# Ordering of the Activation and DVE reads of shared PSUM banks in the SSD phase

A Trainium2 kernel in raw Bass, reviewed for correctness before it was run.

## The reference

~~~python
import math
import jax
import jax.numpy as jnp
from jax import lax
import numpy as np
D_MODEL = 1024
BATCH = 1
SEQ = 1024
DEPTH = 1
DEC_BATCH = 8
DEC_SEQ = 8
PAST_LEN = 1024
PAGE_SIZE = 128
SB_HEADS = 8
SB_HEAD_DIM = 64
SB_WIDTH = SB_HEADS * SB_HEAD_DIM
Q_BLOCK = 128
SB_BIAS_INIT = -6.0
SSM_INNER = D_MODEL
SSM_HEAD_DIM = 64
SSM_HEADS = SSM_INNER // SSM_HEAD_DIM
SSM_GROUPS = 2
SSM_STATE = 128
CONV_WIDTH = 4
SSM_CHUNK = 128
CONV_DIM = SSM_INNER + 2 * SSM_GROUPS * SSM_STATE
PEER_HEADS = 8
PEER_KEYS = 128
PEER_EXPERTS = PEER_KEYS * PEER_KEYS
PEER_KEY_DIM = 256
PEER_TOPK = 16
PEER_TOKEN_BLOCK = 128
EPS = 1e-6
IN_SPLIT_SIZES = (SB_WIDTH, SB_WIDTH, SB_WIDTH, SSM_INNER, CONV_DIM, SSM_HEADS, D_MODEL, D_MODEL)
IN_PROJ_COLS = 3 * SB_WIDTH + SSM_INNER + CONV_DIM + SSM_HEADS + 2 * D_MODEL
kernel_name = 'hybrid_stickbreak_ssd_peer_decode_step'
def _split_points(sizes):
    pts, acc = [], 0
    for s in sizes[:-1]:
        acc += s
        pts.append(acc)
    return pts
def rms_norm(x, w):
    xf = x.astype(jnp.float32)
    y = xf * lax.rsqrt(jnp.mean(xf * xf, axis=-1, keepdims=True) + EPS)
    return (y * w.astype(jnp.float32)).astype(x.dtype)
def stick_breaking_block(q, k, v, q_pos, k_pos, sb_bias):
    z = jnp.einsum('bqhd,bkhd->bhqk', q.astype(jnp.float32), k.astype(jnp.float32)) * (SB_HEAD_DIM ** -0.5)
    z = z + sb_bias.astype(jnp.float32)[None, :, None, None]
    mask = k_pos[None, :] < q_pos[:, None]
    log_keep = jnp.where(mask, jax.nn.log_sigmoid(-z), 0.0)
    after = lax.cumsum(log_keep, axis=3, reverse=True) - log_keep
    w = jnp.where(mask, jnp.exp(jax.nn.log_sigmoid(z) + after), 0.0)
    return jnp.einsum('bhqk,bkhd->bqhd', w, v.astype(jnp.float32)).astype(q.dtype)
def stick_breaking(q, k, v, q_offset, k_pos, sb_bias):
    b, tq, h, d = q.shape
    q_pos = q_offset + jnp.arange(tq)
    if tq > Q_BLOCK and tq % Q_BLOCK == 0:
        nb = tq // Q_BLOCK
        qb = q.reshape(b, nb, Q_BLOCK, h, d).transpose(1, 0, 2, 3, 4)
        pb = q_pos.reshape(nb, Q_BLOCK)
        ob = lax.map(lambda a: stick_breaking_block(a[0], k, v, a[1], k_pos, sb_bias), (qb, pb))
        return ob.transpose(1, 0, 2, 3, 4).reshape(b, tq, h, d)
    return stick_breaking_block(q, k, v, q_pos, k_pos, sb_bias)
def causal_conv(xbc, buf, conv_w, conv_b):
    L = xbc.shape[1]
    xp = jnp.concatenate([buf.astype(xbc.dtype), xbc], axis=1)
    y = sum(xp[:, i:i + L] * conv_w[i] for i in range(CONV_WIDTH)) + conv_b
    return jax.nn.silu(y), xp[:, -(CONV_WIDTH - 1):]
def ssd(x, dt, A, Bm, Cm, h0):
    b, L = x.shape[:2]
    G, R, P, N = SSM_GROUPS, SSM_HEADS // SSM_GROUPS, SSM_HEAD_DIM, SSM_STATE
    Q = min(SSM_CHUNK, L)
    pad = (-L) % Q
    if pad:
        pz = lambda a: jnp.pad(a, [(0, 0), (0, pad)] + [(0, 0)] * (a.ndim - 2))
        x, dt, Bm, Cm = pz(x), pz(dt), pz(Bm), pz(Cm)
    nc = (L + pad) // Q
    xs = x.reshape(b, nc, Q, G, R, P).astype(jnp.float32)
    dts = dt.reshape(b, nc, Q, G, R)
    Bs = Bm.reshape(b, nc, Q, G, N).astype(jnp.float32)
    Cs = Cm.reshape(b, nc, Q, G, N).astype(jnp.float32)
    Acs = jnp.cumsum(dts * A.reshape(G, R), axis=2)
    xdt = xs * dts[..., None]
    causal = jnp.tril(jnp.ones((Q, Q), bool))[:, :, None, None]
    seg = Acs[:, :, :, None] - Acs[:, :, None, :]
    decay = jnp.exp(jnp.where(causal, seg, -jnp.inf))
    cb = jnp.einsum('bcign,bcjgn->bcijg', Cs, Bs)
    y_diag = jnp.einsum('bcijg,bcijgr,bcjgrp->bcigrp', cb, decay, xdt)
    decay_end = jnp.exp(Acs[:, :, -1:] - Acs)
    chunk_states = jnp.einsum('bcjgn,bcjgr,bcjgrp->bcgrpn', Bs, decay_end, xdt)
    chunk_decay = jnp.exp(Acs[:, :, -1])
    def step(hc, inp):
        s, dcy = inp
        return hc * dcy[..., None, None] + s, hc
    h_final, h_starts = lax.scan(step, h0.astype(jnp.float32).reshape(b, G, R, P, N),
                                 (chunk_states.transpose(1, 0, 2, 3, 4, 5), chunk_decay.transpose(1, 0, 2, 3)))
    h_starts = h_starts.transpose(1, 0, 2, 3, 4, 5)
    y_off = jnp.einsum('bcign,bcigr,bcgrpn->bcigrp', Cs, jnp.exp(Acs), h_starts)
    y = (y_diag + y_off).reshape(b, nc * Q, SSM_HEADS, P)[:, :L]
    return y, h_final.reshape(b, SSM_HEADS, P, N)
def token_mixer(h, past_k, past_v, conv_buf, ssm_h0, pos_offset, w_in, sb_bias, conv_w, conv_b, dt_bias, a_log,
                d_skip, ssm_norm_w, w_br_attn, w_br_ssm, w_out):
    b, L, _ = h.shape
    proj = h @ w_in
    q, k, v, z, xbc, dt, ga, gs = jnp.split(proj, _split_points(IN_SPLIT_SIZES), axis=-1)
    q = q.reshape(b, L, SB_HEADS, SB_HEAD_DIM)
    k = k.reshape(b, L, SB_HEADS, SB_HEAD_DIM)
    v = v.reshape(b, L, SB_HEADS, SB_HEAD_DIM)
    if past_k is None:
        k_all, v_all = k, v
    else:
        k_all = jnp.concatenate([past_k.astype(k.dtype), k], axis=1)
        v_all = jnp.concatenate([past_v.astype(v.dtype), v], axis=1)
    k_pos = jnp.arange(k_all.shape[1])
    o_attn = stick_breaking(q, k_all, v_all, pos_offset, k_pos, sb_bias).reshape(b, L, SB_WIDTH)
    xbc_act, new_buf = causal_conv(xbc, conv_buf, conv_w, conv_b)
    xs, Bm, Cm = jnp.split(xbc_act, [SSM_INNER, SSM_INNER + SSM_GROUPS * SSM_STATE], axis=-1)
    dtp = jax.nn.softplus(dt.astype(jnp.float32) + dt_bias.astype(jnp.float32))
    A = -jnp.exp(a_log.astype(jnp.float32))
    xh = xs.reshape(b, L, SSM_HEADS, SSM_HEAD_DIM)
    y, h_new = ssd(xh, dtp, A, Bm.reshape(b, L, SSM_GROUPS, SSM_STATE),
                   Cm.reshape(b, L, SSM_GROUPS, SSM_STATE), ssm_h0)
    y = y + d_skip.astype(jnp.float32)[:, None] * xh.astype(jnp.float32)
    y = y.reshape(b, L, SSM_INNER) * jax.nn.silu(z.astype(jnp.float32))
    gsz = SSM_INNER // SSM_GROUPS
    y = rms_norm(y.reshape(b, L, SSM_GROUPS, gsz), ssm_norm_w.reshape(SSM_GROUPS, gsz))
    y = y.reshape(b, L, SSM_INNER).astype(h.dtype)
    merged = jax.nn.sigmoid(ga) * (o_attn @ w_br_attn) + jax.nn.sigmoid(gs) * (y @ w_br_ssm)
    return merged @ w_out, k, v, new_buf, h_new
def peer(h, peer_w_query, peer_keys1, peer_keys2, peer_u, peer_v):
    b, L, D = h.shape
    T = b * L
    nblk = -(-T // PEER_TOKEN_BLOCK)
    xt = jnp.pad(h.reshape(T, D), ((0, nblk * PEER_TOKEN_BLOCK - T), (0, 0)))
    def block(xb):
        qh = (xb @ peer_w_query).reshape(-1, PEER_HEADS, 2, PEER_KEY_DIM // 2).astype(jnp.float32)
        s1 = jnp.einsum('thd,kd->thk', qh[:, :, 0], peer_keys1.astype(jnp.float32))
        s2 = jnp.einsum('thd,kd->thk', qh[:, :, 1], peer_keys2.astype(jnp.float32))
        v1, i1 = lax.top_k(s1, PEER_TOPK)
        v2, i2 = lax.top_k(s2, PEER_TOPK)
        cand = (v1[..., :, None] + v2[..., None, :]).reshape(-1, PEER_HEADS, PEER_TOPK * PEER_TOPK)
        vals, flat = lax.top_k(cand, PEER_TOPK)
        e = (jnp.take_along_axis(i1, flat // PEER_TOPK, axis=-1) * PEER_KEYS
             + jnp.take_along_axis(i2, flat % PEER_TOPK, axis=-1))
        g = jax.nn.softmax(vals, axis=-1)
        act = jax.nn.gelu(jnp.einsum('thkd,td->thk', peer_u[e], xb).astype(jnp.float32))
        return jnp.einsum('thk,thkd->td', (g * act).astype(xb.dtype), peer_v[e])
    out = lax.map(block, xt.reshape(nblk, PEER_TOKEN_BLOCK, D))
    return out.reshape(-1, D)[:T].reshape(b, L, D)
def layer(x, c, past_k, past_v, conv_buf, ssm_h0, pos_offset, norm1_w, norm2_w, w_ada, b_ada, w_in, sb_bias,
          conv_w, conv_b, dt_bias, a_log, d_skip, ssm_norm_w, w_br_attn, w_br_ssm, w_out,
          peer_w_query, peer_keys1, peer_keys2, peer_u, peer_v):
    mod = (jax.nn.silu(c) @ w_ada + b_ada)[:, None, :]
    sh1, sc1, g1, sh2, sc2, g2 = jnp.split(mod, 6, axis=-1)
    h = rms_norm(x, norm1_w) * (1 + sc1) + sh1
    mix, k_new, v_new, buf_new, h_new = token_mixer(h, past_k, past_v, conv_buf, ssm_h0, pos_offset, w_in, sb_bias,
                                                    conv_w, conv_b, dt_bias, a_log, d_skip, ssm_norm_w,
                                                    w_br_attn, w_br_ssm, w_out)
    x = x + g1 * mix
    h = rms_norm(x, norm2_w) * (1 + sc2) + sh2
    x = x + g2 * peer(h, peer_w_query, peer_keys1, peer_keys2, peer_u, peer_v)
    return x, k_new, v_new, buf_new, h_new
def setup_inputs(seed: int = 0) -> dict:
    key = jax.random.key(seed)
    ks = jax.random.split(key, 32)
    f32 = jnp.float32
    def nrm(k, shape, scale):
        return jax.random.normal(k, shape, f32) * scale
    n_pages = PAST_LEN // PAGE_SIZE
    n_used = DEC_BATCH * n_pages
    n_pool = (5 * n_used + 3) // 4
    page_table = jax.random.permutation(ks[0], n_pool)[:n_used].reshape(DEC_BATCH, n_pages).astype(jnp.int32)
    dt0 = jnp.exp(jax.random.uniform(ks[1], (DEPTH, SSM_HEADS), f32, math.log(1e-3), math.log(1e-1)))
    dt_bias = dt0 + jnp.log(-jnp.expm1(-dt0))
    a_log = jnp.log(jax.random.uniform(ks[2], (DEPTH, SSM_HEADS), f32, 1.0, 16.0))
    return {
        'x_prompt': nrm(ks[3], (BATCH, SEQ, D_MODEL), 1.0),
        'x_sample': nrm(ks[4], (DEC_BATCH, DEC_SEQ, D_MODEL), 1.0),
        'cache_k': nrm(ks[5], (DEPTH, n_pool, PAGE_SIZE, SB_HEADS, SB_HEAD_DIM), 1.0),
        'cache_v': nrm(ks[6], (DEPTH, n_pool, PAGE_SIZE, SB_HEADS, SB_HEAD_DIM), 1.0),
        'state_conv': nrm(ks[7], (DEPTH, DEC_BATCH, CONV_WIDTH - 1, CONV_DIM), 1.0),
        'state_ssm': nrm(ks[8], (DEPTH, DEC_BATCH, SSM_HEADS, SSM_HEAD_DIM, SSM_STATE), 0.5),
        'page_table': page_table,
        'c_prompt': nrm(ks[9], (BATCH, D_MODEL), 1.0),
        'c_sample': nrm(ks[10], (DEC_BATCH, D_MODEL), 1.0),
        'norm1_w': 1.0 + nrm(ks[11], (DEPTH, D_MODEL), 0.02),
        'norm2_w': 1.0 + nrm(ks[12], (DEPTH, D_MODEL), 0.02),
        'w_ada': nrm(ks[13], (DEPTH, D_MODEL, 6 * D_MODEL), 0.5 * D_MODEL ** -0.5),
        'b_ada': nrm(ks[14], (DEPTH, 6 * D_MODEL), 0.02),
        'w_in': nrm(ks[15], (DEPTH, D_MODEL, IN_PROJ_COLS), D_MODEL ** -0.5),
        'sb_bias': SB_BIAS_INIT + nrm(ks[29], (DEPTH, SB_HEADS), 0.1),
        'conv_w': nrm(ks[16], (DEPTH, CONV_WIDTH, CONV_DIM), CONV_WIDTH ** -0.5),
        'conv_b': nrm(ks[17], (DEPTH, CONV_DIM), 0.02),
        'dt_bias': dt_bias,
        'a_log': a_log,
        'd_skip': 1.0 + nrm(ks[18], (DEPTH, SSM_HEADS), 0.02),
        'ssm_norm_w': 1.0 + nrm(ks[19], (DEPTH, SSM_INNER), 0.02),
        'w_br_attn': nrm(ks[20], (DEPTH, SB_WIDTH, D_MODEL), SB_WIDTH ** -0.5),
        'w_br_ssm': nrm(ks[21], (DEPTH, SSM_INNER, D_MODEL), SSM_INNER ** -0.5),
        'w_out': nrm(ks[22], (DEPTH, D_MODEL, D_MODEL), D_MODEL ** -0.5),
        'peer_w_query': nrm(ks[23], (DEPTH, D_MODEL, PEER_HEADS * PEER_KEY_DIM), D_MODEL ** -0.5),
        'peer_keys1': nrm(ks[24], (DEPTH, PEER_KEYS, PEER_KEY_DIM // 2), (PEER_KEY_DIM // 2) ** -0.5),
        'peer_keys2': nrm(ks[25], (DEPTH, PEER_KEYS, PEER_KEY_DIM // 2), (PEER_KEY_DIM // 2) ** -0.5),
        'peer_u': nrm(ks[26], (DEPTH, PEER_EXPERTS, D_MODEL), D_MODEL ** -0.5),
        'peer_v': nrm(ks[27], (DEPTH, PEER_EXPERTS, D_MODEL), 0.5),
        'norm_f_w': 1.0 + nrm(ks[28], (D_MODEL,), 0.02),
    }
def reference(x_prompt, x_sample, cache_k, cache_v, state_conv, state_ssm, page_table, c_prompt, c_sample,
              norm1_w, norm2_w, w_ada, b_ada, w_in, sb_bias, conv_w, conv_b, dt_bias, a_log, d_skip, ssm_norm_w,
              w_br_attn, w_br_ssm, w_out, peer_w_query, peer_keys1, peer_keys2, peer_u, peer_v, norm_f_w):
    n_seq, n_pages = page_table.shape
    past_len = n_pages * PAGE_SIZE
    xp, xs = x_prompt, x_sample
    kp_l, vp_l, bp_l, hp_l, ks_l, vs_l, bs_l, hs_l = [], [], [], [], [], [], [], []
    for d in range(DEPTH):
        lw = (norm1_w[d], norm2_w[d], w_ada[d], b_ada[d], w_in[d], sb_bias[d], conv_w[d], conv_b[d], dt_bias[d],
              a_log[d], d_skip[d], ssm_norm_w[d], w_br_attn[d], w_br_ssm[d], w_out[d], peer_w_query[d],
              peer_keys1[d], peer_keys2[d], peer_u[d], peer_v[d])
        buf0 = jnp.zeros((xp.shape[0], CONV_WIDTH - 1, CONV_DIM), xp.dtype)
        h00 = jnp.zeros((xp.shape[0], SSM_HEADS, SSM_HEAD_DIM, SSM_STATE), jnp.float32)
        xp, kp, vp, bp, hp = layer(xp, c_prompt, None, None, buf0, h00, 0, *lw)
        past_k = cache_k[d][page_table].reshape(n_seq, past_len, SB_HEADS, SB_HEAD_DIM)
        past_v = cache_v[d][page_table].reshape(n_seq, past_len, SB_HEADS, SB_HEAD_DIM)
        xs, ksn, vsn, bsn, hsn = layer(xs, c_sample, past_k, past_v, state_conv[d], state_ssm[d], past_len, *lw)
        kp_l.append(kp); vp_l.append(vp); bp_l.append(bp); hp_l.append(hp)
        ks_l.append(ksn); vs_l.append(vsn); bs_l.append(bsn); hs_l.append(hsn)
    y_prompt = rms_norm(xp, norm_f_w)
    y_sample = rms_norm(xs, norm_f_w)
    return (y_prompt, y_sample, jnp.stack(kp_l), jnp.stack(vp_l), jnp.stack(bp_l), jnp.stack(hp_l),
            jnp.stack(ks_l), jnp.stack(vs_l), jnp.stack(bs_l), jnp.stack(hs_l))
_drawn_inputs = setup_inputs
def setup_inputs(seed=0):
    import zlib
    import numpy as np
    out = dict(_drawn_inputs(seed))
    spreads = {}
    factors = {'cache_k': 3.865,
     'cache_v': 3.474,
     'norm2_w': 4.865,
     'sb_bias': 8.0,
     'd_skip': 8.0,
     'ssm_norm_w': 8.0,
     'norm_f_w': 2.744}
    for name, (base, spread) in spreads.items():
        noise = np.random.default_rng([zlib.crc32(name.encode()), seed]).standard_normal(out[name].shape)
        drawn = base * np.exp(spread * noise) if base else spread * noise
        out[name] = jnp.asarray(drawn.astype(out[name].dtype))
    for name, factor in factors.items():
        out[name] = (out[name] * factor).astype(out[name].dtype)
    return out
~~~

## The kernel before

This version failed with a data race:

~~~text
PsumBankConflict: PSUM bank conflict (core 0): Activation READ(bc_ps) and the earlier DVE READ(bc_ps) both use PSUM bank 6, partitions 0-31, and nothing orders them: the earlier instruction is DVE instruction #915 and engine Activation is only synchronized with DVE instructions through #911. Two engines may not access one 2048-byte PSUM bank within the same 32-partition quadrant at the same time, reads included and whether or not their bytes overlap (here partitions 0-127 on DVE and 0-127 on Activation): the bank is one single-ported RAM per partition and the hardware does not arbitrate. On trn2 the NEFF runs to completion and NRT reports TRAINIUM_NC_ERROR_TYPE_PSUM_COLLISION (NRT_EXEC_COMPLETED_WITH_ERR, code 1004), a colliding read can return corrupted data and a colliding Activation or DVE write is mostly dropped; measured for every pairing of a PE write, an Activation read or write and a DVE read or write in one block, clean across quadrants and across banks. Order the two with a semaphore wait, or put them on different banks. (neuron-cc's scheduler fences such pairs, in a pass concourse does not run; Tile serializes the accesses to each PSUM bank.)
Prior Instruction I-10844 : DVE TensorTensor wait:S[bc_done]>=1 out=[dt.float32@cbm_set:[[256, 128], [1, 256]]] in=[dt.float32@bc_ps_set+256:[[512, 128], [1, 256]], dt.float32@const_set+384:[[1100, 128], [0, 2], [1, 128]]] op=AluOpType.mult  update:S[cbm_ready]++1
[cut]
~~~

Parts that the change does not touch are left out, as marked.

~~~python
from contextlib import ExitStack, contextmanager
import numpy as np
import concourse.bass as bass
from concourse import mybir
ALU = mybir.AluOpType
ACT = mybir.ActivationFunctionType
AX = mybir.AxisListType
F32 = mybir.dt.float32
F16 = mybir.dt.float16
I32 = mybir.dt.int32
U32 = mybir.dt.uint32
P = 128
D = 1024
KC = D // P
SEQ = 1024
NSEQ = 8
LS = 8
TS = NSEQ * LS
T = SEQ + TS
SPLITS = ((0, 384), (384, 384), (768, 320))
NS = len(SPLITS)
HEADS, HD = 8, 64
AW = HEADS * HD
SH, SP_ = 16, 64
NG, NST = 2, 128
CW = 4
CONV = D + 2 * NG * NST
PAGE = 128
NPAGE = 8
POOL = 80
EPS = 1e-6
CLAMP = 30.0
TILES = SEQ // P
TP = (TILES + 1) * P
EH, TOPK, NK = 8, 16, 128
GRP = 4
NGRP = NK // GRP
TB = 32
TD = (TILES - 1) * P - TS
NTB = TD // TB
DSPLITS = ((0, TD // 2), (TD // 2, TD // 2))
ND = len(DSPLITS)
FULL = EH * TOPK
NROWS = 2 * FULL
ROW_W = T - TD
SUB = 16
NSUB = P // SUB
LEAD, TURN, TAIL = 8, 28, 8
HALF_TURN = TURN // 2
SWEPT = NK // 2
CH_Q, CH_K, CH_Z, CH_X, CH_G = 0, 4, 8, 16, 28
NCH = 44
RING = 4
MOD_FIRST = 2 * KC
NMOD = 6 * KC
C_ONE, C_NEG, C_NTRI, C_TRI, C_STRICT, C_ID, C_IOTA, C_BTRI, C_BSTRICT, C_SEQ, C_PAIR, C_TOK, C_SIDE = (
    0, 128, 256, 384, 512, 640, 768, 896, 960, 1024, 1032, 1096, 1098)
NCONST = 1100
W_N1, W_N2, W_NF, W_SSM, W_DSKIP, W_BADA, W_SB, W_CB, W_CW, W_DTB, W_AL = (
    0, 8, 16, 24, 32, 40, 88, 96, 108, 156, 172)
NPAR = 188
# ... lines 62 to 103 left out
def build(nc, a):
    with ExitStack() as top:
        taken = []
        def sem(name):
            taken.append(nc.alloc_semaphore(name=name))
            return taken[-1]
        def keep(name, shape, dt=F32):
            return top.enter_context(nc.sbuf_tensor(name, shape, dt))
# ... lines 112 to 123 left out
        with nc.sbuf_tensor("dt_tok", [P, TILES + 1, SH], F32) as s["dt_tok"]:
            with nc.sbuf_tensor("x", [P, KC, T], F32) as s["x"], \
                    nc.sbuf_tensor("squares", [P, KC, T], F32) as s["y"]:
                ada_phase(nc, a, s, sem)
            with nc.sbuf_tensor("v_tok", [P, TILES + 1, AW], F32) as s["v_tok"]:
# ... lines 129 to 133 left out
            with nc.sbuf_tensor("y", [P, KC, T], F32) as s["y"]:
                ssd_phase(nc, a, s, sem)
                with nc.sbuf_tensor("x_again", [P, KC, T], F32) as s["x"]:
# ... lines 137 to 139 left out
        a["sc"] = nc.dram_tensor("tmp_sc", (TILES + 1, P, 2 * EH, NK), F32, kind="Internal").ap()
        a["g"] = nc.dram_tensor("tmp_g", (NK, P, TD), F32, kind="Internal").ap()
        a["g_rows"] = nc.dram_tensor("tmp_g_rows", (NK, P, ROW_W), F32, kind="Internal").ap()
        s["row_v"], s["row_g"] = keep("row_v", [P, NROWS], U32), keep("row_g", [P, NROWS], U32)
        s["row_gate"] = keep("row_gate", [P, NROWS])
        with nc.sbuf_tensor("h_parts", [P, 2, KC, T], F16) as s["h16"], \
                nc.sbuf_tensor("u_chunks", [P, 4, KC, P], F32) as s["u"], \
                nc.sbuf_tensor("u_parts", [P, 2, 4, KC, P], F16) as s["u16"]:
# ... lines 148 to 214 left out
class Sweep:
    STEP = 8
    def __init__(self, nc, ctx, sem, name, a, s, first, count, ring, spare, step=STEP, also=()):
# ... lines 218 to 220 left out
        own = ctx.enter_context(nc.sbuf_tensor(name + "_sweep", [P, fresh, KC * P], F32)) if fresh else None
# ... lines 222 to 237 left out
class Scales:
    ROWS, N = 32, 3
    def __init__(self, nc, sb, sem, s, psum):
# ... lines 241 to 246 left out
        self.value = sb("scales", [P, 2 * self.N])
        self.found, self.turned, self.powered, self.spread, self.ready = (
            sem("tops_found"), sem("tops_turned"), sem("powered"), sem("scales_spread"), sem("scales_ready"))
    def turn(self, pe, c):
# ... lines 251 to 253 left out
    def spread_out(self, pe, c):
        pe.wait_ge(self.powered, c + 1)
        pe.matmul(self.ps[:, P:P + 2 * self.N], self.s["const"][0:self.ROWS, C_ONE:C_ONE + P],
                  self.diag[:, :, :], start=True, stop=True).then_inc(self.spread, 1)
    def powers(self, dve, link, c):
        dve.wait_ge(self.turned, c + 1)
# ... lines 260 to 269 left out
    POWERS_LINKS = 5
    def take(self, dve, link, c):
        dve.wait_ge(self.spread, c + 1)
        link(dve.tensor_copy(self.value[:, :], self.ps[:, P:P + 2 * self.N]))
def triple(pe, bank, left, right, first, last):
# ... lines 275 to 288 left out
def ada_phase(nc, a, s, sem):
    N = 1 + NSEQ
    GROUP = 4
    GROUPS = MOD_FIRST // GROUP
    with ExitStack() as ctx:
        ring = ctx.enter_context(nc.sbuf_tensor("ada_ring", [P, MOD_FIRST, KC, P], F32))
        cond = ctx.enter_context(nc.sbuf_tensor("cond", [P, KC, N], F32))
        rows = ctx.enter_context(nc.sbuf_tensor("mod_rows", [N, MOD_FIRST, P], F32))
        cond_act = s["cond_act"]
        mod_ps = ctx.enter_context(nc.psum_tensor("mod_ps", [N, GROUPS, 512], F32))
        turn_ps = ctx.enter_context(nc.psum_tensor("mod_turned", [P, MOD_FIRST, N], F32))
        sum_ps = ctx.enter_context(nc.psum_tensor("sum_ps", [P, NS, 512], F32))
# ... lines 301 to 363 left out
def project_phase(nc, a, s, sem):
    TURNS = NCH // RING
    with ExitStack() as ctx:
        def sb(name, shape):
            return ctx.enter_context(nc.sbuf_tensor(name, shape, F32))
        ring = sb("in_ring", [P, RING, KC, P])
        w16 = ctx.enter_context(nc.sbuf_tensor("in_parts", [P, 2, RING, KC, P], F16))
        h16 = ctx.enter_context(nc.sbuf_tensor("h_parts_in", [P, 2, KC, T], F16))
# ... lines 372 to 382 left out
        ps = ctx.enter_context(nc.psum_tensor("in_ps", [P, 2 * NS, 512], F32))
        ps_v = ctx.enter_context(nc.psum_tensor("v_ps", [P, 512], F32))
        ps_dt = ctx.enter_context(nc.psum_tensor("dt_ps", [P, 512], F32))
# ... lines 386 to 399 left out
        scales = Scales(nc, lambda n, shape, dt=F32: ctx.enter_context(nc.sbuf_tensor(n + "_in", shape, dt)),
                        lambda n: sem(n + "_in"), s, ps_dt)
        S_H, S_W = 0, 1
# ... lines 403 to 405 left out
        with nc.Block() as block:
# ... lines 407 to 538 left out
            def _(dve):
# ... lines 540 to 626 left out
                PER = 1 + 1 + Scales.POWERS_LINKS + 2
# ... lines 628 to 647 left out
STEPS = [(sp, kb, max(0, kb - 4 * sp) * P) for sp in range(2) for kb in range(4 * sp + 3, -1, -1)]
NSTEP = len(STEPS)
HALF = SEQ // 2
def attend_phase(nc, a, s, sem):
    with ExitStack() as ctx:
        def sb(name, shape):
            return ctx.enter_context(nc.sbuf_tensor(name, shape, F32))
# ... lines 655 to 663 left out
        NC_ = AW // P
        pages = ctx.enter_context(nc.sbuf_tensor("pages", [1, NSEQ * NPAGE], I32))
# ... lines 666 to 669 left out
        ROWS = 2 * LS
        SKEW = P + ROWS
# ... lines 672 to 686 left out
        zs = ctx.enter_context(nc.psum_tensor("z_ps", [P, 4, 512], F32))
        os_ = ctx.enter_context(nc.psum_tensor("o_ps", [P, 512], F32))
        zp = ctx.enter_context(nc.psum_tensor("zp_ps", [P, NPAGE * PAGE], F32))
        op = ctx.enter_context(nc.psum_tensor("op_ps", [P, 512], F32))
# ... lines 691 to 717 left out
        NDIAG = sum(kb >= 4 * sp for sp, kb, _ in STEPS)
        diag_no = {n: sum(kb >= 4 * sp for sp, kb, _ in STEPS[:n]) for n in range(NSTEP)}
        NLATER = sum(kb > 0 for _, kb, _ in STEPS)
        later_no = {n: sum(kb > 0 for _, kb, _ in STEPS[:n]) for n in range(NSTEP)}
        SLOTS = dict(scores=0, keep=5, turn=7, clamp=9, log=10, soften=11, later=12, sums=15, weights=17,
                     values=18, kept=23)
        SLOTS_OF_FIRST = dict(scores=5, keep=9, turn=10, clamp=11, log=13, soften=14, later=15, sums=17,
# ... lines 725 to 1173 left out
def ssd_phase(nc, a, s, sem):
    with ExitStack() as ctx:
        def sb(name, shape):
            return ctx.enter_context(nc.sbuf_tensor(name, shape, F32))
        def ps(name, cols):
            return ctx.enter_context(nc.psum_tensor(name, [P, cols], F32))
        NX = CONV // P
        PER_G = SH // NG
# ... lines 1182 to 1199 left out
        PART = SH // 4
        xc_in, zc_in = [sem(f"ssd_x_in{r}") for r in range(3)], [sem(f"ssd_z_in{r}") for r in range(2)]
        dta_done, spread, xt_done, bc_done = sem("dta_done"), sem("spread"), sem("xt_done"), sem("bc_done")
        xdt_ready, cbm_ready, seg_part, st_taken = (
            sem("xdt_ready"), sem("cbm_ready"), sem("seg_part"), sem("state_taken"))
        grown, seg_exp, tail_in, y_done, st_done, taken = (
            sem("grown"), sem("seg_exp"), sem("tail_in"), sem("y_done"), sem("st_done"), sem("ssd_taken"))
        b_ready, acs_done, dta_ready = sem("b_ready"), sem("acs_done"), sem("dta_ready")
        dt_act = sem("dt_act")
        chain = sem("ssd_chain")
# ... lines 1210 to 1218 left out
        HALF_RING = RING // 2
# ... lines 1220 to 1227 left out
        with nc.Block() as block:
# ... lines 1229 to 1268 left out
            def _(pe):
# ... lines 1270 to 1278 left out
                def both(c, n):
                    if c >= 1:
                        pe.wait_ge(b_ready, c)
                        pe.wait_ge(cbm_ready, c)
                    for g in range(NG):
                        b, ct = xc[:, c % 3, KC + g, 0:n], xc[:, c % 3, KC + NG + g, 0:n]
                        pe.transpose(bc_ps[0:n, g * NST:(g + 1) * NST], b, ident)
                        mm = pe.matmul(bc_ps[0:n, 256 + g * P:256 + g * P + n], b, ct, start=True, stop=True)
                    mm.then_inc(bc_done, 1)
                def spread_out(c, n, k):
                    turn = c * 4 + k
                    if turn >= 2:
                        pe.wait_ge(grown, turn - 1)
                        pe.wait_ge(seg_part, turn - 1)
                    for m in range(PART):
                        h = k * PART + m
                        to = (k % 2) * 512 + m * P
                        mm = pe.matmul(ab_ps[:, to:to + n], dta[0:n, c, h:h + 1].to_broadcast([n, P]), tri(n),
                                       start=True, stop=True)
                    mm.then_inc(spread, 1)
                def results(c, heads_):
                    if heads_[0] == 0:
                        pe.wait_ge(tail_in, c + 1)
                        pe.wait_ge(taken, c + 2)
                        if c >= 1:
                            pe.wait_ge(st_taken, c)
                    r = c % 2
                    for h in heads_:
                        rows, k = (h % 2) * SP_, h // 2
                        out = y_ps[rows:rows + SP_, k * P:(k + 1) * P]
                        pe.matmul(out, xdt_[:, r, h, :], seg_[:, r, h, :], start=True, stop=False)
                        mm = pe.matmul(out, st[:, h * SP_:(h + 1) * SP_], grow_[:, r, h, :], start=False, stop=True)
                    if heads_[-1] == SH - 1:
                        mm.then_inc(y_done, 1)
                def state(c):
                    if c + 1 < TILES:
                        pe.wait_ge(xdt_ready, c + 2)
                    for g in range(NG):
                        mm = pe.matmul(st_ps[:, g * 512:(g + 1) * 512], btok_[:, c % 2, g, :],
                                       heads(xend_[:, c % 2], g), start=True, stop=True)
                    mm.then_inc(st_done, 1)
                def part_of_mod(c, half):
                    if half == 0:
                        pe.wait_ge(ada_in, c * 16 + 16)
                        pe.wait_ge(mod_kept, c + 1)
                    own = slice(half * HALF_RING, (half + 1) * HALF_RING)
                    for k in range(KC):
                        mm = pe.matmul(mod_ps[:, own.start * P:own.stop * P], s["cond_act"][:, k, :], ring[:, own, k, :],
                                       start=(k == 0), stop=(k == KC - 1), skip_group_check=True)
                    if half == 1:
                        mm.then_inc(mod_summed, 1)
                pe.sem_inc(mod_summed, 1)
                pe.wait_ge(dta_ready, 1)
                pe.matmul(acs_ps[:, 0:TILES * SH], const[:, C_TRI:C_TRI + P], dta[:, 0:TILES, :], start=True,
                          stop=True).then_inc(acs_done, 1)
                transposed(0, P)
                both(0, P)
                for k in range(4):
                    spread_out(0, P, k)
                for c in range(TILES):
                    if c + 1 < TILES:
                        transposed(c + 1, P)
                        both(c + 1, P)
                        spread_out(c + 1, P, 0)
                        spread_out(c + 1, P, 1)
                    results(c, range(0, SH // 2))
                    if c + 1 < TILES:
                        spread_out(c + 1, P, 2)
                        spread_out(c + 1, P, 3)
                    results(c, range(SH // 2, SH))
                    state(c)
                    part_of_mod(c, 0)
                    part_of_mod(c, 1)
                pe.wait_ge(mod_kept, TILES + 1)
                turned = y_ps[:, 0:(NMOD - MOD_FIRST) * (1 + NSEQ)].rearrange("p (c q) -> p c q", q=1 + NSEQ)
                pe.wait_ge(taken, TILES + 2)
                for c in range(NMOD - MOD_FIRST):
                    mm = pe.transpose(turned[:, c, :], mod_rows[:, c, :],
                                      const[0:1 + NSEQ, C_ID:C_ID + 1 + NSEQ])
                mm.then_inc(mod_turned, 1)
                pe.wait_ge(mod_kept, TILES + 2)
                n = TS
                transposed(TILES, n)
                both(TILES, n)
                pe.matmul(acs_ps[0:n, 0:SH], tri(n), dta[0:n, TILES, :], start=True, stop=True).then_inc(acs_done, 1)
                for k in range(4):
                    spread_out(TILES, n, k)
                xdt, seg, grow, xend, btok = (x[:, 0] for x in (xdt_, seg_, grow_, xend_, btok_))
                pe.wait_ge(tail_in, TILES + 1)
                for h in range(SH):
                    rows, c = (h % 2) * SP_, h // 2
                    pe.matmul(y_ps[rows:rows + SP_, c * P:c * P + n], xdt[0:n, h, :], seg[0:n, h, 0:n],
                              start=(c % 4 == 0), stop=True, skip_group_check=True)
                for q in range(NSEQ):
                    pe.wait_ge(h0_in[q % 2], 16 * (q // 2 + 1))
                    for h in range(SH):
                        rows, c = (h % 2) * SP_, h // 2
                        mm = pe.matmul(y_ps[rows:rows + SP_, c * P + q * LS:c * P + (q + 1) * LS],
                                       h0[:, q % 2, h * SP_:(h + 1) * SP_], grow[:, h, q * LS:(q + 1) * LS],
                                       start=False, stop=True, skip_group_check=True)
                    if q == NSEQ - 1:
                        mm.then_inc(y_done, 1)
                    pe.wait_ge(own_b, q + 1)
                    if q:
                        pe.wait_ge(s_free, q)
                    for g in range(NG):
                        mm = pe.matmul(st_ps[:, g * 512:(g + 1) * 512], bseq[0:n, q % 2, g, :],
                                       heads(xend, g)[0:n], start=True, stop=True)
                    mm.then_inc(st_done, 1)
            @block.scalar
            def _(act):
                act.wait_ge(dta_done, 1)
                for x in (s["dt_tok"][:, 0:TILES, :], s["dt_tok"][0:TS, TILES, :]):
                    act.activation(x, x, ACT.Exp)
                act.activation(neg_a[:, :], par[:, W_AL:W_AL + SH], ACT.Exp).then_inc(dt_act, 1)
                act.wait_ge(dt_act, 1)
                act.activation(s["dt_tok"][:, 0:TILES, :], s["dt_tok"][:, 0:TILES, :], ACT.Ln, bias=1.0)
                act.activation(s["dt_tok"][0:TS, TILES, :], s["dt_tok"][0:TS, TILES, :], ACT.Ln,
                               bias=1.0).then_inc(dt_act, 1)
                def middle(c, n):
                    r = c % 2
                    act.wait_ge(bc_done, c + 1)
                    if c >= 2:
                        act.wait_ge(st_done, c - 1)
                    act.copy(btok_[0:n, r, :, :],
                             bc_ps[0:n, 0:256].rearrange("p (g k) -> p g k", g=NG)).then_inc(b_ready, 1)
                    for k in range(4):
                        act.wait_ge(spread, c * 4 + k + 1)
                        src = ab_ps[:, (k % 2) * 512:(k % 2 + 1) * 512].rearrange("p (h i) -> p h i", i=P)
                        act.activation(grow_[:, r, k * PART:(k + 1) * PART, 0:n], src[:, :, 0:n],
                                       ACT.Exp).then_inc(grown, 1)
                    act.wait_ge(seg_part, c * 4 + 4)
                    act.activation(seg_[0:n, r, :, 0:n], seg_[0:n, r, :, 0:n], ACT.Exp).then_inc(seg_exp, 1)
                for c in range(TILES):
                    middle(c, P)
                middle(TILES, TS)
            @block.vector
            def _(dve):
                link = Chain(dve, chain)
                dve.sem_inc(taken, 2)
                link.mark(dve.memset(st[:, :], 0.0))
                dve.tensor_copy(dta[:, 0:TILES, :], s["dt_tok"][:, 0:TILES, :])
                link.link(dve.tensor_copy(dta[0:TS, TILES, :], s["dt_tok"][0:TS, TILES, :]))
                dve.tensor_scalar(s["dt_tok"][:, 0:TILES, :], dta[:, 0:TILES, :], CLAMP, None, ALU.min)
                dve.tensor_scalar(s["dt_tok"][0:TS, TILES, :], dta[0:TS, TILES, :], CLAMP, None,
                                  ALU.min).then_inc(dta_done, 1)
                dve.wait_ge(dt_act, 2)
                for rows, t in ((P, slice(0, TILES)), (TS, slice(TILES, TILES + 1))):
                    dt = s["dt_tok"][0:rows, t, :]
                    link.link(dve.tensor_tensor(dt, dt, dta[0:rows, t, :], ALU.max))
                    w = neg_a[0:rows, :].unsqueeze(1).to_broadcast([rows, t.stop - t.start, SH])
                    link.link(dve.scalar_tensor_tensor(dta[0:rows, t, :], dt, -1.0, w, ALU.mult, ALU.mult))
                dve.sem_inc(dta_ready, 1)
                dve.wait_ge(acs_done, 1)
                link.link(dve.tensor_copy(acs_all[:, :, :].rearrange("p c h -> p (c h)"), acs_ps[:, 0:TILES * SH]))
                def start(c, n):
                    r = c % 2
                    tri = const[0:n, C_TRI:C_TRI + n] if n == P else const[0:n, C_BTRI:C_BTRI + n]
                    dve.wait_ge(xt_done, c + 1)
                    for g in range(NG):
                        ins = dve.tensor_tensor(
                            heads(xdt_[:, r], g)[0:n],
                            xt_ps[0:n, g * 512:(g + 1) * 512].rearrange("p (h k) -> p h k", k=SP_),
                            s["dt_tok"][0:n, c, g * PER_G:(g + 1) * PER_G].unsqueeze(2).to_broadcast([n, PER_G, SP_]),
                            ALU.mult)
                    ins.then_inc(xdt_ready, 1)
                    dve.wait_ge(bc_done, c + 1)
                    cb = bc_ps[0:n, 256:512].rearrange("p (g i) -> p g i", g=NG)[:, :, 0:n]
                    dve.tensor_tensor(cbm[0:n, :, 0:n], cb, tri.unsqueeze(1).to_broadcast([n, NG, n]),
                                      ALU.mult).then_inc(cbm_ready, 1)
                    if n < P:
                        dve.wait_ge(acs_done, 2)
                        link.link(dve.tensor_copy(acs[0:n, :], acs_ps[0:n, 0:SH]))
                    for k in range(4):
                        dve.wait_ge(spread, c * 4 + k + 1)
                        for m in range(PART):
                            h, at = k * PART + m, (k % 2) * 512 + m * P
                            lead = acs[0:n, h:h + 1] if n < P else acs_all[:, c, h:h + 1]
                            ins = dve.tensor_scalar(seg_[0:n, r, h, 0:n], ab_ps[0:n, at:at + n], lead, 0.0,
                                                    ALU.subtract, ALU.min)
                        ins.then_inc(seg_part, 1)
                def scale(c, n):
                    r = c % 2
                    grow = grow_[:, r]
                    dve.wait_ge(grown, c * 4 + 4)
                    if n == P:
                        link.link(dve.tensor_copy(decay_[:, r, :], grow[:, :, P - 1]))
                    else:
                        own = grow[:, :, 0:n].rearrange("p h (q l) -> p h q l", l=LS)[:, :, :, LS - 1]
                        link.link(dve.tensor_copy(growth[:, :, :], own))
                    for g in range(NG):
                        ct = xc[:, c % 3, KC + NG + g, 0:n].unsqueeze(1).to_broadcast([P, PER_G, n])
                        x = heads(grow, g)[:, :, 0:n]
                        dve.tensor_tensor(x, x, ct, ALU.mult)
                    dve.wait_ge(seg_exp, c + 1)
                def kernel_(c, n):
                    dve.wait_ge(cbm_ready, c + 1)
                    for g in range(NG):
                        x = heads(seg_[:, c % 2], g)[0:n, :, 0:n]
                        dve.tensor_tensor(x, x, cbm[0:n, g, 0:n].unsqueeze(1).to_broadcast([n, PER_G, n]), ALU.mult)
                def close(c, t, n):
                    dve.wait_ge(zc_in[c % 2], 16 * (c // 2 + 1))
                    y = s["y"][:, :, t]
                    for k in range(KC):
                        ins = dve.scalar_tensor_tensor(y[:, k, :], xc[:, c % 3, k, 0:n],
                                                       par[:, W_DSKIP + k:W_DSKIP + k + 1],
                                                       y_ps[:, k * P:k * P + n], ALU.mult, ALU.add)
                    link.link(ins)
                    dve.tensor_tensor(y, y, zc[:, c % 2, :, 0:n], ALU.mult).then_inc(taken, 1)
                def keep_rows(c):
                    dve.wait_ge(mod_summed, c + 2)
                    dve.tensor_copy(mod_rows[:, c * RING:(c + 1) * RING, :],
                                    mod_ps.rearrange("q (c m) -> q c m", m=P)).then_inc(mod_kept, 1)
                def prepare(c):
                    r = c % 2
                    start(c, P)
                    scale(c, P)
                    link.link(dve.tensor_copy(end[:, :], seg_[:, r, :, P - 1]))
                    kernel_(c, P)
                    dve.wait_ge(xdt_ready, c + 1)
                    dve.tensor_tensor(xend_[:, r, :, :], xdt_[:, r, :, :],
                                      end[:, :].unsqueeze(2).to_broadcast([P, SH, SP_]),
                                      ALU.mult).then_inc(tail_in, 1)
                def finish(c):
                    dve.wait_ge(y_done, c + 1)
                    st3 = st[:, :].rearrange("p (h k) -> p h k", k=SP_)
                    link.link(dve.tensor_tensor(st3, st3, decay_[:, c % 2, :].unsqueeze(2).to_broadcast([P, SH, SP_]),
                                                ALU.mult))
                    dve.wait_ge(st_done, c + 1)
                    dve.tensor_tensor(st[:, :], st[:, :], st_ps[:, :], ALU.add).then_inc(st_taken, 1)
                    close(c, slice(c * P, (c + 1) * P), P)
                    keep_rows(c)
                dve.sem_inc(mod_kept, 1)
                prepare(0)
                for c in range(TILES):
                    if c >= 1:
                        finish(c - 1)
                    if c + 1 < TILES:
                        prepare(c + 1)
                finish(TILES - 1)
                xdt, seg, grow, xend, btok = (x[:, 0] for x in (xdt_, seg_, grow_, xend_, btok_))
                n = TS
                dve.wait_ge(mod_turned, 1)
                offset = s["par"][:, W_BADA + MOD_FIRST:W_BADA + NMOD].unsqueeze(2)
                dve.tensor_tensor(s["mod"][:, MOD_FIRST:NMOD, :],
                                  y_ps[:, 0:(NMOD - MOD_FIRST) * (1 + NSEQ)].rearrange("p (c q) -> p c q", q=1 + NSEQ),
                                  offset.to_broadcast([P, NMOD - MOD_FIRST, 1 + NSEQ]), ALU.add).then_inc(mod_kept, 1)
                start(TILES, n)
                scale(TILES, n)
                last = seg[0:n, :, 0:n].rearrange("p h (q l) -> p h q l", l=LS)[:, :, :, LS - 1]
                pick = h1[0:n, 0, 0:SH * NSEQ].rearrange("p (h q) -> p h q", q=NSEQ)
                mask = const[0:n, C_SEQ:C_SEQ + NSEQ]
                link.link(dve.tensor_tensor(pick, last, mask.unsqueeze(1).to_broadcast([n, SH, NSEQ]), ALU.mult))
                link.link(dve.tensor_reduce(end[0:n, :], pick, AX.X, ALU.add))
                kernel_(TILES, n)
                dve.tensor_tensor(xend[0:n, :, :], xdt[0:n, :, :],
                                  end[0:n, :].unsqueeze(2).to_broadcast([n, SH, SP_]), ALU.mult).then_inc(tail_in, 1)
                for q in range(NSEQ):
                    slot = q % 2
                    if q >= 2:
                        dve.wait_ge(st_done, TILES + q - 1)
                        dve.wait_ge(st_out[slot], 16 * (q // 2))
                    dve.tensor_scalar(bseq[0:n, slot, :, :], btok[0:n, :, :], mask[:, q:q + 1], None,
                                      ALU.mult).then_inc(own_b, 1)
                    dve.wait_ge(h0_in[slot], 16 * (q // 2 + 1))
                    link.link(dve.tensor_tensor(
                        h1[:, slot, :].rearrange("p (h k) -> p h k", k=SP_),
                        h0[:, slot, :].rearrange("p (h k) -> p h k", k=SP_),
                        growth[:, :, q].unsqueeze(2).to_broadcast([P, SH, SP_]), ALU.mult))
                    dve.wait_ge(st_done, TILES + q + 1)
                    dve.tensor_tensor(h1[:, slot, :], h1[:, slot, :], st_ps[:, 0:1024], ALU.add).then_inc(s_free, 1)
                dve.wait_ge(y_done, TILES + 1)
                close(TILES, slice(SEQ, T), n)
                dve.wait_ge(taken, TILES + 3)
def add_gated(dve, link, dst, gate, src, src_sample, spare):
    for t0, ap in src:
        n = ap.shape[-1]
        dve.scalar_tensor_tensor(dst[:, t0:t0 + n], ap, gate[:, 0:1], dst[:, t0:t0 + n], ALU.mult, ALU.add)
    own = dst[:, SEQ:T].rearrange("p (q l) -> p q l", l=LS)
    g = gate[:, 1:].unsqueeze(2).to_broadcast([P, NSEQ, LS])
    link.link(dve.tensor_tensor(spare, src_sample.rearrange("p (q l) -> p q l", l=LS), g, ALU.mult))
    return dve.tensor_tensor(own, own, spare, ALU.add)
def merge_phase(nc, a, s, sem):
    with ExitStack() as ctx:
        def sb(name, shape):
            return ctx.enter_context(nc.sbuf_tensor(name, shape, F32))
        NA = AW // P
        o = sb("o_all", [P, NA, T])
        wa = sb("wa", [P, 2, NA, P])
        wb = sb("wb", [P, 2, KC, P])
        gates = sb("gates", [P, 2, 2, T])
        part = sb("part", [P, NS, 384])
        spare = sb("spare", [P, 2, NSEQ, LS])
        ps = ctx.enter_context(nc.psum_tensor("merge_ps", [P, 2 * NS, 512], F32))
        o_in = sem("o_in")
        br_in = [sem(f"br_in{u}") for u in range(2)]
        out_in = [sem(f"out_in{u}") for u in range(2)]
        y_ready, br_done, br_taken, parted = sem("y_ready"), sem("br_done"), sem("br_taken"), sem("parted")
        mix_done, mix_taken, x_out, h_scaled = sem("mix_done"), sem("mix_taken"), sem("x_out"), sem("h2_scaled")
        banks_taken, x_back = sem("banks_taken"), sem("x_back")
        chain = sem("merge_chain")
        y, h, x = s["y"], s["h"], s["x"]
        HALF_C = KC // NG
        rstds = [s["rstd"], sb("rstd_group", [P, T])]
        group = [Norm(nc, sem, f"group{g}", y[:, g * HALF_C:(g + 1) * HALF_C, :],
                      h[:, g * HALF_C:(g + 1) * HALF_C, :], s, ps[:, g * NS:(g + 1) * NS, :], HALF_C, rstds[g])
                 for g in range(NG)]
        norm = Norm(nc, sem, "norm2", x, y, s, ps)
        EACH = 5
        sweep = Sweep(nc, ctx, sem, "merge", a, s, SWEPT, NK - SWEPT, EACH, [], 2 * EACH, range(2 * EH))
        with nc.Block() as block:
            @block.gpsimd
            def _(pool):
                sweep.gpsimd(pool)
            @block.sync
            def _(sp):
                sp.dma_start(o[:, :, :], a["o"].rearrange("(c p) t -> p c t", p=P)).then_inc(o_in, 16)
                def branch(m, u):
                    sp.dma_start(wa[:, u, :, :], a["w_attn"][m]).then_inc(br_in[u], 16)
                    sp.dma_start(wb[:, u, :, :], a["w_ssm"][m]).then_inc(br_in[u], 16)
                    sp.dma_start(gates[:, u, 0, :], a["proj"][m + CH_G]).then_inc(br_in[u], 16)
                    sp.dma_start(gates[:, u, 1, :], a["proj"][m + (CH_G + KC)]).then_inc(br_in[u], 16)
                for u in range(2):
                    branch(u, u)
                sp.dma_start(x[:, :, :], a["x"]).then_inc(x_back, 16)
                with sp.Fori(1, KC // 2) as i:
                    for u in range(2):
                        sp.wait_ge(br_taken, (i - 1) * (2 * NS) + (u + 1) * NS)
                        branch(i * 2 + u, u)
                for u in range(2):
                    sp.wait_ge(br_taken, (KC - 2 + u + 1) * NS)
                    sp.dma_start(wb[:, u, :, :], a["w_out"][u]).then_inc(out_in[u], 16)
                with sp.Fori(1, KC // 2) as i:
                    for u in range(2):
                        sp.wait_ge(mix_done, (i - 1) * (2 * NS) + (u + 1) * NS)
# ... lines 1614 to 1699 left out
def query_phase(nc, a, s, sem):
    with ExitStack() as ctx:
        def sb(name, shape, dt=F32):
            return ctx.enter_context(nc.sbuf_tensor(name, shape, dt))
# ... lines 1704 to 1710 left out
        q_ps = ctx.enter_context(nc.psum_tensor("query_ps", [P, 4, 512], F32))
        sc_ps = ctx.enter_context(nc.psum_tensor("score_ps", [P, 3, 512], F32))
        scale_ps = ctx.enter_context(nc.psum_tensor("scale_ps", [P, 512], F32))
# ... lines 1714 to 1720 left out
        S_H, S_U, S_W = 0, 1, 2
        h, h16, u, u16, units = s["h"], s["h16"], s["u"], s["u16"], s["units"]
        BANK = ((0, 4), (4, 8), (8, 9))
# ... lines 1724 to 1878 left out
GATE_UP = 4096.0
A_BITS = 28
U_SCALE, DOT_UNIT, A_SCALE, A_UNIT, V_SCALE, V_UNIT, W_SCALE, Q_UNIT = range(8)
# ... lines 1882 to 1887 left out
def dots_phase(nc, a, s, sem):
    with ExitStack() as ctx:
        def sb(name, shape, dt=F32):
            return ctx.enter_context(nc.sbuf_tensor(name, shape, dt))
        K2, HK, NT = 2 * EH, EH * TOPK, TILES + 1
        FEW = 4
        NFIRST = FEW * TOPK
        NCAND = NFIRST + (TOPK - FEW) * FEW
# ... lines 1896 to 1923 left out
        ps = ctx.enter_context(nc.psum_tensor("dot_ps", [P, NS, 512], F32))
        w_ps = ctx.enter_context(nc.psum_tensor("w_ps", [P, 4, 512], F32))
        pick_ps = ctx.enter_context(nc.psum_tensor("pick_ps", [P, 512], F32))
# ... lines 1927 to 1941 left out
        LOW = -3.0e38
        LOOPS = (NK - LEAD - TAIL) // TURN
        WG = P // 4
# ... lines 1945 to 1955 left out
        ONEHOT_AT = {1: 0, 2: 1, 4: 2, 5: 3, 7: 4, 8: 5, 10: 6, 11: 7}
        DENSE = TILES - 1
        PART = DENSE - 1
# ... lines 1959 to 1969 left out
        with nc.Block() as block:
# ... lines 1971 to 2138 left out
            def _(dve):
# ... lines 2140 to 2240 left out
                SELECT_LINKS = 10 + 5 + 2 + 2 + 2
# ... lines 2242 to 2348 left out
def sums_phase(nc, a, s, sem):
    with ExitStack() as ctx:
        def sb(name, shape, dt=F32):
            return ctx.enter_context(nc.sbuf_tensor(name, shape, dt))
# ... lines 2353 to 2357 left out
        RR, BATCH = 5, 8
# ... lines 2359 to 2364 left out
        BANKS, HELD = 4, 4
        ps = ctx.enter_context(nc.psum_tensor("totals_ps", [P, BANKS + HELD, 512], F32))
# ... lines 2367 to 2378 left out
        PER = KC * ND
        EVERY = PER // HELD
        MOVED = PER - HELD
        NBATCH = NROWS // BATCH
        WORKED = NGRP - 2
        big = [s["h"][:, :, t * P:(t + 1) * P] for t in range(TILES - 1, TILES)]
        FULLS = len(big) * FULL
        BACKS = len(big) * 2 + 2
        LAST = NGRP - 1
        LOOPS = (NGRP - 2) // 2
        x_in = sem("x_in2")
        first_in = [sem(f"first_group_in{j}") for j in range(GRP)]
        GATED_AT = {5: (0, 1, 2), 6: (3, 4, 5), 7: (6, 7)}
# ... lines 2392 to 2634 left out
def final_phase(nc, a, s, sem):
    with ExitStack() as ctx:
        x = s["acc"]
        squares = ctx.enter_context(nc.sbuf_tensor("squares_end", [P, KC, T], F32))
        ps = ctx.enter_context(nc.psum_tensor("end_ps", [P, NS, 512], F32))
# ... lines 2640 to 2660 left out
OUTS = {
# ... lines 2662 to 2706 left out
SCRATCH = {"proj": (NCH, P, T), "o": (AW, T), "x_mid": (P, KC, T), "w": (NTB, P, NK, TB)}
def kernel(**inputs):
# ... lines 2709 to 2712 left out
    for name, v in laid_out({k: np.asarray(v) for k, v in inputs.items()}).items():
        arrays[f"in_{name}"] = np.ascontiguousarray(v)
        a[name] = nc.dram_tensor(f"in_{name}", v.shape, mybir.dt.from_np(v.dtype), kind="ExternalInput").ap()
    for name, shape in OUTS.items():
        a[name] = nc.dram_tensor(name, shape, F32, kind="ExternalOutput").ap()
    for name, shape in SCRATCH.items():
        a[name] = nc.dram_tensor(f"tmp_{name}", shape, F32, kind="Internal").ap()
# ... lines 2720 to 2734 left out
~~~

## The change

In the SSD phase, Activation and DVE both read the PE results in `bc_ps` and `ab_ps`, and these reads shared a bank with nothing ordering them. The change makes DVE the second reader. It waits on `b_ready` before reading the C·B block of `bc_ps`, and on `grown` before each quarter of `ab_ps`. The `grown` wait in `scale` then becomes redundant and is dropped.

~~~diff
--- before.py
+++ after.py
@@ -1441,17 +1441,17 @@
                             xt_ps[0:n, g * 512:(g + 1) * 512].rearrange("p (h k) -> p h k", k=SP_),
                             s["dt_tok"][0:n, c, g * PER_G:(g + 1) * PER_G].unsqueeze(2).to_broadcast([n, PER_G, SP_]),
                             ALU.mult)
                     ins.then_inc(xdt_ready, 1)
-                    dve.wait_ge(bc_done, c + 1)
+                    dve.wait_ge(b_ready, c + 1)
                     cb = bc_ps[0:n, 256:512].rearrange("p (g i) -> p g i", g=NG)[:, :, 0:n]
                     dve.tensor_tensor(cbm[0:n, :, 0:n], cb, tri.unsqueeze(1).to_broadcast([n, NG, n]),
                                       ALU.mult).then_inc(cbm_ready, 1)
                     if n < P:
                         dve.wait_ge(acs_done, 2)
                         link.link(dve.tensor_copy(acs[0:n, :], acs_ps[0:n, 0:SH]))
                     for k in range(4):
-                        dve.wait_ge(spread, c * 4 + k + 1)
+                        dve.wait_ge(grown, c * 4 + k + 1)
                         for m in range(PART):
                             h, at = k * PART + m, (k % 2) * 512 + m * P
                             lead = acs[0:n, h:h + 1] if n < P else acs_all[:, c, h:h + 1]
                             ins = dve.tensor_scalar(seg_[0:n, r, h, 0:n], ab_ps[0:n, at:at + n], lead, 0.0,
@@ -1459,9 +1459,8 @@
                         ins.then_inc(seg_part, 1)
                 def scale(c, n):
                     r = c % 2
                     grow = grow_[:, r]
-                    dve.wait_ge(grown, c * 4 + 4)
                     if n == P:
                         link.link(dve.tensor_copy(decay_[:, r, :], grow[:, :, P - 1]))
                     else:
                         own = grow[:, :, 0:n].rearrange("p h (q l) -> p h q l", l=LS)[:, :, :, LS - 1]
~~~

## The check

The check is the build for the chip, then a run in the instruction-level simulator with its race detector on. The run must end, and the outputs must be finite and agree with the reference within bounds. The ways it can end:

A. it passes
B. a data race: two accesses to the same memory (SBUF, PSUM or DRAM) that nothing orders, a PSUM bank conflict among them
C. a semaphore race: a wait that different increments can meet, or an increment or clear that is not ordered with a wait and can change what the wait sees
D. deadlock or hang: instructions wait on each other for ever, whether the build finds the cycle, the simulator stops, or the run times out
E. NaN or inf turns up in an output or on the way
F. wrong values: finite, but they differ from the reference by more than the check allows
G. a read of memory that was never written or still holds another tile's data, or an access out of bounds
H. the build refuses the kernel: no space, an operand or instruction that the hardware rules do not allow, or a check of the builder such as low-precision accumulation
I. the chip stops the program with an error

## The review, before the run

The rule at stake is in the Trainium skill's "PSUM — Partial Sum Buffer": two engines may not touch one bank in one 32-partition quadrant at once, reads included. Each bank with two readers therefore needs a total order.

**`bc_ps` (bank 6).** PE writes it in `both`, Activation reads columns 0:256 and DVE reads 256:512.
- Within chunk c, Activation's copy ends with `.then_inc(b_ready, 1)`, and DVE now has `dve.wait_ge(b_ready, c + 1)`. `b_ready` rises once per `middle`, so c+1 means chunk c's copy is done.
- Across chunks, `both(c+1)` waits `b_ready` and `cbm_ready` at c+1. Activation's next copy waits `bc_done` at c+2, so it follows DVE's chunk-c read through PE.
- DVE no longer waits `bc_done` itself. PE's write is still ordered before its read, because Activation waited `bc_done` before the copy.

**`ab_ps` (two banks, chosen by `k % 2`).** Turn t = 4c+k.
- Activation reads after `spread` t+1 and raises `grown`. DVE then waits `grown` t+1, so same-turn reads are ordered.
- PE refills the bank for turn t only after `grown` and `seg_part` reach t-1, which means turn t-2 was read by both engines. Activation's turn t thus follows DVE's turn t-2. Example: turn 4 (c=1, k=0) waits 3, which covers turn 2.
- Activation on turn t+1 beside DVE on turn t uses the other 512-column half, which is another bank if the tensor starts on a bank boundary. The 512- and 1024-column shapes in use suggest it does.
- In the tail, n=64 uses the same counts. `grown` and `seg_part` each end at 36.

**Removed wait.** `scale` reads `grow_` after `start`, whose last quarter waited `grown` at c*4+4. That is the very value removed, so nothing is lost.

**Deadlock.** The new edges are DVE on Activation's copy and on each exponential.
- Before `grown`, Activation's `middle(c)` needs `bc_done`, `st_done` at c-1 (when c≥2) and `spread`.
- `st_done` c-1 comes from `state(c-2)`, and DVE has already waited for that in `finish(c-2)`, which precedes `prepare(c)`.
- `spread` for k=2 needs `seg_part` from k=0 of the same chunk, and that needs only `grown` for k=0. For c=0, `spread` 1 and 2 need neither `grown` nor `seg_part`, so the chain starts.
- Activation waits `seg_part` at 4c+4 only after its fourth `grown`. No cycle appears.
- In the tail, DVE waits `b_ready` 9, then `acs_done` 2, then `grown` 33. PE issues `both(TILES)`, the acs matmul and the spreads in that order, so this is safe.

**Other PSUM in the phase.**
- `y_ps`: PE waits `taken` at c+2, and DVE reads after `y_done`. Safe.
- `st_ps`: `state` waits `xdt_ready` at c+2, and DVE reads after `st_done`. In the tail, `s_free` and `st_done` alternate PE and DVE. The `transposed` helper is not shown; its reuse waits have to be assumed.
- `mod_ps`: ordered by `mod_kept` and `mod_summed`. The first `mod_kept` increment follows the linked copy out of `acs_ps`, which also covers the two sharing a bank.
- Activation reads only `bc_ps` and `ab_ps` in PSUM here, so no other Activation/DVE read pair exists in this phase.

**SBUF.** `seg_` and `grow_` are double-buffered. DVE's rewrite of `seg_` follows `y_done`; Activation's rewrites of `btok_` and `grow_` follow `st_done`. Unchanged.

**Semaphores.** `b_ready` and `grown` each have one incrementing engine and monotone counts. A second waiting engine adds no ambiguity.

**Numerics and build.** Operands, shapes and arithmetic are identical, so wrong values, NaN or a build refusal would need another cause.

**Least trusted place.** The earlier run stopped at chunk 0 of this phase, so it shows nothing about bank order in the merge, query, dots and sums phases, most of which are not shown. A read pair in `dot_ps`, `pick_ps` or `totals_ps`, or a PE write beside a read in other columns of one bank, would surface only now. Some signs favour those phases: per-bank ranges in `BANK`, a `banks_taken` semaphore, and three earlier phases that got through.

Chances: A 70%, B 22%, C 1%, D 2%, E 0.5%, F 2%, G 1%, H 1%, I 0.5%.

Forecast: A.

## The result

The version failed with a data race.

~~~text
RaceCondition: Single-core race (core 0)
WRITE(cbm) without proper synchronization with prior op READ(cbm) which is DVE instruction #936, but this WRITE is only synchronized with DVE instructions through #935.
Prior Instruction I-10873 : DVE TensorTensor wait:S[cbm_ready]>=1 out=[dt.float32@seg_set:[[4096, 128], [1, 1024]]] in=[dt.float32@seg_set:[[4096, 128], [1, 1024]], dt.float32@cbm_set:[[256, 128], [0, 8], [1, 128]]] op=AluOpType.mult 
Current Instruction I-10881 : DVE TensorTensor wait:S[b_ready]>=2 out=[dt.float32@cbm_set:[[256, 128], [1, 256]]] in=[dt.float32@bc_ps_set+256:[[512, 128], [1, 256]], dt.float32@const_set+384:[[1100, 128], [0, 2], [1, 128]]] op=AluOpType.mult  update:S[cbm_ready]++1
~~~

## The repair

A later version passed the same check. Against the failing version:

~~~diff
--- before.py
+++ after.py
@@ -1429,18 +1429,20 @@
                     w = neg_a[0:rows, :].unsqueeze(1).to_broadcast([rows, t.stop - t.start, SH])
                     link.link(dve.scalar_tensor_tensor(dta[0:rows, t, :], dt, -1.0, w, ALU.mult, ALU.mult))
                 dve.sem_inc(dta_ready, 1)
                 dve.wait_ge(acs_done, 1)
                 link.link(dve.tensor_copy(acs_all[:, :, :].rearrange("p c h -> p (c h)"), acs_ps[:, 0:TILES * SH]))
                 def start(c, n):
                     r = c % 2
                     tri = const[0:n, C_TRI:C_TRI + n] if n == P else const[0:n, C_BTRI:C_BTRI + n]
                     dve.wait_ge(xt_done, c + 1)
+                    if c >= 1:
+                        dve.wait_ge(tail_in, c)
                     for g in range(NG):
                         ins = dve.tensor_tensor(
                             heads(xdt_[:, r], g)[0:n],
                             xt_ps[0:n, g * 512:(g + 1) * 512].rearrange("p (h k) -> p h k", k=SP_),
                             s["dt_tok"][0:n, c, g * PER_G:(g + 1) * PER_G].unsqueeze(2).to_broadcast([n, PER_G, SP_]),
                             ALU.mult)
                     ins.then_inc(xdt_ready, 1)
                     dve.wait_ge(b_ready, c + 1)
                     cb = bc_ps[0:n, 256:512].rearrange("p (g i) -> p g i", g=NG)[:, :, 0:n]
~~~

## Why

**The fault.** `cbm` has no chunk index. `start(c)` writes `cbm[0:n, :, 0:n]` and `kernel_(c)` reads `cbm[0:n, g, 0:n]`, while its neighbours `seg_`, `xdt_`, `grow_` and `xend_` carry `r` or `c % 2`. `start(1)` therefore overwrites what `kernel_(0)` reads. Both instructions are on DVE, and the race detector does not accept program order alone for that.

**Counting to the message.** The earlier report fixes #915 as chunk 0's `cbm` write.
- #916 to #931 are the sixteen `tensor_scalar` instructions (four quarters, `PART` of four).
- #932 is the linked `decay_` copy, and #933 and #934 are the two `grow` multiplies.
- #935 is `link.link(dve.tensor_copy(end[:, :], seg_[:, r, :, P - 1]))`.
- #936 and #937 are the two multiplies of `kernel_(0)`, and #938 is the `xend_` multiply that raises `tail_in`.
- #939 and #940 write `xdt_` for chunk 1, and #941 is the failing `cbm` write.

The message says "only synchronized with DVE instructions through #935" and names #936 as the unprotected read. So #935 is the last link, and nothing after it is known to be complete. #937 also reads `cbm` and is equally uncovered.

**Why the other waits do not help.** `xt_done` at 2 and `b_ready` at 2 come from PE and Activation. Up to and including `both(1)`, the visible PE waits reach `cbm_ready` 1 and `seg_part` 2. Before its chunk 1 copy, Activation has waited `seg_part` 4, which is #931. In the printed code `tail_in` is first awaited in `results(0)`, which PE issues after `both(1)`. The `xt_done` wait brings in no more either, or the tool would have reported a higher number.

**Why this trip.** The loop runs `finish(c - 1)` only under `if c >= 1:`, so `prepare(1)` follows `prepare(0)` directly. From `prepare(2)` on, `finish` lies between, and its `link.link` on the state multiply comes after the previous `kernel_`. `finish(TILES - 1)` does the same before the tail. By reading, then, only the step from chunk 0 to chunk 1 is bare.

**The reviewed change.** It did not create this race. The old wait on `bc_done` at 2 carried no more knowledge of DVE than `b_ready` at 2, which follows it. The older run stopped at an Activation read conflicting with #915, before it could report this one. That the older code raced here is inferred and not run. The new waits did their own work: this run got past the reported `bc_ps` pair and as far as chunk 1's `cbm` write.

**The repair.** `if c >= 1:` and `dve.wait_ge(tail_in, c)` are its only lines, and both belong to the cure. `tail_in` rises once per `prepare`, on the `xend_` multiply after both `kernel_` reads. At `start(1)` a count of 1 covers #938, past #936 and #937. The increment is always issued earlier on the same queue, so the wait cannot hang. It is a real ordering, and it passed. On later trips it looks redundant. A narrower repair, such as a wait only at chunk 1 or a second `cbm` slot, was not run.

`Chain` is not printed, so how `link` waits is inferred from its use and from the number in the message.

## On a chip

Harm on a chip is not established. The Trainium skill's page "VectorE: DVE Perf Modes" measures same-engine read-after-write going stale with no semaphore, and says one intervening DVE instruction removes it. Here the order is write after read with four DVE instructions between #936 and #941, a case no page measures, so the checker's objection is all that is shown.

## The review in hindsight

The forecast was A, with B at 22%, and the place named for B was wrong. The step that failed is "**SBUF.** `seg_` and `grow_` are double-buffered." It lists buffers with two slots and closes with "Unchanged." `cbm`, the buffer written by the very instruction whose wait was edited, is never checked.

Unchanged SBUF code was taken as sound, and no pair of accesses on one engine was examined. The review itself observed that "The earlier run stopped at chunk 0 of this phase", but drew from it only a doubt about later phases. Chunk 1 of the same phase was just as untested.

The code showed it. `cbm` has no `r`, and the reads in `kernel_` are plain calls without `link.link`. The loop skips `finish` on its first trip, so `start(1)` follows `prepare(0)` with no link or visible wait covering those reads. The frequent `link.link` calls between DVE instructions were a visible sign that same-engine order had to be made explicit.

The PSUM part held up as far as the run went: the reported `bc_ps` conflict did not return.

## What to carry to other kernels

When a fix moves a failure that stopped the run early, everything after the old stopping point is untested, including the next trip of the same loop. List every buffer without a slot index and find what orders each rewrite after the previous trip's last read, on the same engine as well as across engines. Look hardest at the first trip of a software pipeline, where a skipped stage may hold the only wait that orders the others.
